# A change to a kernel

A Trainium2 kernel in raw Bass. Each change is traced through the code before it is run; then its result is given, and at the end why.

## The inputs

From the reference program:

~~~python
D_MODEL = 1024
BATCH = 1
SEQ = 256
DEPTH = 1
MEM_LEN = 256
MOBA_HEADS = D_MODEL // 128
MOBA_HEAD_DIM = 64
MOBA_WIDTH = MOBA_HEADS * MOBA_HEAD_DIM
MOBA_BLOCK = 256
MOBA_TOPK = 3
MOBA_Q_CHUNK = 32
GLA_HEADS = 4
GLA_VAL_DIM = (D_MODEL // 2) // GLA_HEADS
GLA_KEY_DIM = GLA_VAL_DIM // 2
GLA_K_WIDTH = GLA_HEADS * GLA_KEY_DIM
GLA_V_WIDTH = GLA_HEADS * GLA_VAL_DIM
GLA_GATE_RANK = 16
GLA_GATE_TEMP = 16.0
GLA_CHUNK = 64
MIX_WIDTH = MOBA_WIDTH + GLA_V_WIDTH
IN_SPLITS = (MOBA_WIDTH, MOBA_WIDTH, MOBA_WIDTH, GLA_K_WIDTH, GLA_K_WIDTH, GLA_V_WIDTH, GLA_V_WIDTH, GLA_GATE_RANK)
IN_WIDTH = 3 * MOBA_WIDTH + 2 * GLA_K_WIDTH + 2 * GLA_V_WIDTH + GLA_GATE_RANK
XATTN_HEADS = 4
XATTN_HEAD_DIM = D_MODEL // XATTN_HEADS
D_FF = 4 * D_MODEL
LN_EPS = 1e-5
RMS_EPS = 1e-6
DEEPNORM_ALPHA = (2.0 * DEPTH) ** 0.25
DEEPNORM_BETA = (8.0 * DEPTH) ** -0.25
kernel_name = "hymba_moba_gla_deepnorm_layer"
_drawn_inputs = setup_inputs
def setup_inputs(seed: int = 0) -> dict:
    key = jax.random.key(seed)
    ks = jax.random.split(key, 32)
    f32 = jnp.float32
    def nrm(k, shape, fan_in, gain=1.0):
        return jax.random.normal(k, shape, f32) * (gain * fan_in ** -0.5)
    L = DEPTH
    b = DEEPNORM_BETA
    in_gains = (1.0, 1.0, b, 1.0, 1.0, b, 1.0, 1.0)
    pieces = [nrm(ks[10 + i], (L, D_MODEL, w), D_MODEL, g) for i, (w, g) in enumerate(zip(IN_SPLITS, in_gains))]
    w_in = jnp.concatenate(pieces, axis=-1)
    xkv = jnp.concatenate([nrm(ks[20], (L, D_MODEL, D_MODEL), D_MODEL), nrm(ks[21], (L, D_MODEL, D_MODEL), D_MODEL, b)], axis=-1)
    return {
        "x": jax.random.normal(ks[0], (BATCH, SEQ, D_MODEL), f32),
        "mem": jax.random.normal(ks[1], (BATCH, MEM_LEN, D_MODEL), f32),
        "w_in": w_in,
        "w_gate_up": nrm(ks[2], (L, GLA_GATE_RANK, GLA_K_WIDTH), GLA_GATE_RANK),
        "b_gate": 0.1 * jax.random.normal(ks[3], (L, GLA_K_WIDTH), f32),
        "gla_norm_g": 1.0 + 0.02 * jax.random.normal(ks[4], (L, GLA_VAL_DIM), f32),
        "w_mix_o": nrm(ks[5], (L, MIX_WIDTH, D_MODEL), MIX_WIDTH, b),
        "ln1_g": 1.0 + 0.02 * jax.random.normal(ks[6], (L, D_MODEL), f32),
        "ln1_b": 0.02 * jax.random.normal(ks[7], (L, D_MODEL), f32),
        "w_xq": nrm(ks[8], (L, D_MODEL, D_MODEL), D_MODEL),
        "w_xkv": xkv,
        "w_xo": nrm(ks[9], (L, D_MODEL, D_MODEL), D_MODEL, b),
        "ln2_g": 1.0 + 0.02 * jax.random.normal(ks[22], (L, D_MODEL), f32),
        "ln2_b": 0.02 * jax.random.normal(ks[23], (L, D_MODEL), f32),
        "w_ff1": nrm(ks[24], (L, D_MODEL, D_FF), D_MODEL, b),
        "w_ff2": nrm(ks[25], (L, D_FF, D_MODEL), D_FF, b),
        "ln3_g": 1.0 + 0.02 * jax.random.normal(ks[26], (L, D_MODEL), f32),
        "ln3_b": 0.02 * jax.random.normal(ks[27], (L, D_MODEL), f32),
    }
def setup_inputs(seed=0):
    import zlib
    import numpy as np
    out = dict(_drawn_inputs(seed))
    spreads = {}
    factors = {'w_gate_up': 2.839,
     'b_gate': 7.089,
     'gla_norm_g': 25.296,
     'ln1_g': 2.716,
     'ln1_b': 2.861,
     'ln2_g': 7.664,
     'ln2_b': 7.863,
     'ln3_g': 7.821,
     'ln3_b': 8.73}
    for name, (base, spread) in spreads.items():
        noise = np.random.default_rng([zlib.crc32(name.encode()), seed]).standard_normal(out[name].shape)
        drawn = base * np.exp(spread * noise) if base else spread * noise
        out[name] = __import__('jax').numpy.asarray(drawn.astype(out[name].dtype))
    for name, factor in factors.items():
        out[name] = (out[name] * factor).astype(out[name].dtype)
    return out
~~~

## The kernel

This version passes the check below. Parts that the changes do not touch are left out, as marked.

~~~python
from contextlib import ExitStack
import numpy as np
import concourse.bass as bass
from concourse import mybir
D = 1024
S = 256
P = 128
HA, DA = 8, 64
HG, DK, DV = 4, 64, 128
CHUNK = 64
RANK = 16
HX, DX = 4, 256
F = 4 * D
GATE_TEMP = 16.0
LN_EPS, RMS_EPS = 1e-5, 1e-6
ALPHA = 2.0 ** 0.25
QA, KA, VA, QG, KG, VG, RG, GL = 0, 512, 1024, 1536, 1792, 2048, 2560, 3072
LEVELS = [64, 32, 16, 8, 4, 2, 1]
SLOPES = [2.0 ** (-8.0 * (h + 1) / HA) for h in range(HA)]
MASKED = -1e36
C_ID, C_DIST, C_MASK = 0, P, P + 3 * P
N_CONST = C_MASK + len(LEVELS) * P
G = 8
# ... lines 24 to 34 left out
CHUNKS = [
# ... lines 36 to 43 left out
N_FRONT = len(CHUNKS)
C_FF1_0, C_FF1_1, C_FF2_0, C_LOOP = N_FRONT, N_FRONT + 1, N_FRONT + 2, N_FRONT + 3
C_LAST = C_LOOP + 2 * (G - 2)
MEM_CHUNK = 6
def unit(chunk, half):
    return 1 + 2 * chunk + half + (chunk >= MEM_CHUNK)
MEM_UNIT = unit(MEM_CHUNK, 0) - 1
RAW = 4
POOL_UNITS = [unit(12, 1)]
def lo_count(u):
    return u + 1 - sum(v <= u for v in POOL_UNITS)
FRONT_FILLS = (
    [("glr", 4), ("qg", 0), ("kg", 1), ("z", 5), ("qa0", 2), ("qa1", 3), ("ka0", 0), ("ka1", 1), ("va0", 2)]
    + [(f"score{h}", 4 + h) for h in range(4)] + [("va1", 3), ("vg0", 0)]
# ... lines 58 to 65 left out
    + [("xq0", 0), ("xq1", 1), ("cs0", 4), ("xq2", 2), ("cs1", 5), ("xq3", 3), ("cs2", 6), ("cpt0", 4), ("cpt1", 5)]
    + [("cs3", 7), ("cpv0", 4), ("cpv1", 5), ("cpt2", 6), ("cpv2", 6)]
    + [("xo00", 0), ("cpt3", 7), ("xo01", 1), ("cpv3", 7), ("xo10", 2), ("xo11", 3)]
    + [("yt00", 4), ("yt01", 5), ("yt10", 6), ("yt11", 7)]
)
FILL = {}
for _name, _bank in FRONT_FILLS:
    FILL[_name] = (_bank, sum(b == _bank for b, _ in FILL.values()))
CHUNK_END = {0: "kg", 1: "qa1", 2: "ka1", 3: "va1", 4: "vg1", 5: "rg1", 6: "xk1", 7: "xk3", 8: "xv01",
             10: "mo11", 11: "xv11", 12: "xq1", 13: "xq3", 15: "xo11"}
ROWS_END = {9: 1, 14: 2, C_FF2_0: 3}
FF_BASE = [sum(b == bank for b, _ in FILL.values()) for bank in range(8)]
def build(nc, x, xT, memT, w_in, w_gate_up, b_gate, gla_norm_g, w_mix_o, ln1_g, ln1_b, w_xq, w_xkv,
          w_xo, ln2_g, ln2_b, w_ff1, w_ff2, ln3_g, ln3_b, consts, out):
    f32, f32r, i32 = mybir.dt.float32, mybir.dt.float32r, mybir.dt.int32
    ALU, ACT, AX = mybir.AluOpType, mybir.ActivationFunctionType, mybir.AxisListType
# ... lines 82 to 84 left out
    with ctx:
        def sb(name, shape, dt=f32):
            return ctx.enter_context(nc.sbuf_tensor(name, shape, dt))
        def sem(name):
            return ctx.enter_context(nc.semaphore(name))
        raw = sb("raw", [P, RAW, 2048])
        w_hi = sb("w_hi", [P, 2, 2, 2048], f32r)
        w_lo = sb("w_lo", [P, 2, 2, 2048], f32r)
        actA_hi = sb("actA_hi", [P, 8, S], f32r)
        actA_lo = sb("actA_lo", [P, 8, S], f32r)
        actB_hi = sb("actB_hi", [P, 8, S], f32r)
        actB_lo = sb("actB_lo", [P, 8, S], f32r)
        X = sb("X", [P, 2, D])
# ... lines 98 to 106 left out
        wglr = sb("wglr", [P, 8, RANK])
        wgu = sb("wgu", [RANK, 256])
        glrT = sb("glrT", [RANK, S])
        bgate = sb("bgate", [P, 2])
        headsel = sb("headsel", [P, 2])
        gnorm = sb("gnorm", [P, DV])
# ... lines 113 to 128 left out
        ident = const[:, C_ID:C_ID + P]
# ... lines 130 to 148 left out
        relu = att[:, 0:1024].rearrange("p (b n) -> p b n", b=2)
        def level_mask(n):
            return const[:, C_MASK + n * P:C_MASK + (n + 1) * P].bitcast(i32)
        bank = [ctx.enter_context(nc.psum_tensor(f"bank{b}", [P, 512], f32)) for b in range(8)]
        bank_full = [sem(f"bank_full{b}") for b in range(8)]
        bank_free = [sem(f"bank_free{b}") for b in range(8)]
        raw_in = [sem(f"raw_in{r}") for r in range(RAW)]
        hi_done = sem("hi_done")
        lo_done = sem("lo_done")
        pool_lo = sem("pool_lo")
        rows_used = sem("rows_used")
        wglr_in, wgu_in, const_in, small_in, x_in = map(sem, ("wglr_in", "wgu_in", "const_in", "small_in", "x_in"))
        ln_in = [sem(f"ln_in{n}") for n in range(3)]
# ... lines 162 to 174 left out
        sq_done, hid_hi, hid_lo = map(sem, ("sq_done", "hid_hi", "hid_lo"))
        def wait_full(eng, name):
            b, before = FILL[name]
            eng.wait_ge(bank_full[b], before + 1)
            return bank[b]
        def freed(name):
            return bank_free[FILL[name][0]]
        def wait_out(eng, name):
            b, before = FILL[name]
            eng.wait_ge(bank_free[b], before + 1)
        def wait_lo(eng, u):
            if u in POOL_UNITS:
                eng.wait_ge(pool_lo, POOL_UNITS.index(u) + 1)
            else:
                eng.wait_ge(lo_done, lo_count(u))
        def half_view(u):
            return raw[:, u % RAW, :]
        block = ctx.enter_context(nc.Block())
        @block.sync
        def _(sp):
            def chunk_source(c, half):
                name, kind, at = CHUNKS[c]
                w = weights[name]
                if kind == "cols":
                    return w[half * 512:(half + 1) * 512, at:at + 512].rearrange("(a p) n -> p a n", p=P)
                return w[at + half * 256:at + (half + 1) * 256, :].rearrange("(a p) n -> p a n", p=P)
            def load(u, src, tiles):
                if u >= RAW:
                    wait_lo(sp, u - RAW)
                if u == RAW:
                    sp.wait_ge(bank_full[FILL["glr"][0]], 1)
                sp.dma_start(half_view(u).rearrange("p (a n) -> p a n", a=tiles), src).then_inc(raw_in[u % RAW], 16)
            def load_chunk(c):
                for half in range(2):
                    load(unit(c, half), chunk_source(c, half), 4 if CHUNKS[c][1] == "cols" else 2)
            def load_ln(n):
                g, b = ln_rows[n]
                sp.dma_start(lng, g.partition_broadcast(P)).then_inc(ln_in[n], 16)
                sp.dma_start(lnb, b.partition_broadcast(P)).then_inc(ln_in[n], 16)
            load(0, xT.rearrange("(a p) s -> p a s", p=P), 8)
            sp.dma_start(wglr[:], w_in[:, GL:GL + RANK].rearrange("(a p) n -> p a n", p=P)).then_inc(wglr_in, 16)
            sp.dma_start(wgu[:], w_gate_up).then_inc(wgu_in, 16)
            sp.dma_start(bgate[:], b_gate).then_inc(small_in, 16)
            sp.dma_start(gnorm[:], gla_norm_g.partition_broadcast(P)).then_inc(small_in, 16)
            load_chunk(0)
            sp.dma_start(const[:], consts).then_inc(const_in, 16)
            for c in range(1, 6):
                load_chunk(c)
            load(MEM_UNIT, memT.rearrange("(a p) s -> p a s", p=P), 8)
            load_chunk(6)
            sp.dma_start(X[:], x.rearrange("(t p) n -> p t n", p=P)).then_inc(x_in, 16)
            load_chunk(7)
            load_chunk(8)
# ... lines 228 to 234 left out
            def load_ff1(u, g):
                sp.dma_start(raw[:, u % RAW, :].rearrange("p (a n) -> p a n", a=4),
                             ff1_src[u % 2][:, :, bass.ds(g * 512, 512)]).then_inc(raw_in[u % RAW], 16)
            def load_ff2(u, g):
                sp.dma_start(raw[:, u % RAW, :].rearrange("p (a n) -> p a n", a=2),
                             w_ff2[bass.ds(g * 512 + (u % 2) * 256, 256), :].rearrange("(a p) n -> p a n", p=P))\
                    .then_inc(raw_in[u % RAW], 16)
# ... lines 242 to 272 left out
        def _(pool):
# ... lines 274 to 315 left out
            for n in range(3):
                if n == 1:
                    for k, u in enumerate(POOL_UNITS):
                        pool.wait_ge(hi_done, u + 1)
                        pool.tensor_tensor(w_lo[:, 0, 1, :], half_view(u), w_hi[:, 0, 1, :].bitcast(f32), ALU.subtract)\
                            .then_inc(pool_lo, 1)
                for t in range(2):
# ... lines 323 to 325 left out
        @block.scalar
        def _(act):
            def hi(u, dst, chunk=None):
                act.wait_ge(raw_in[u % RAW], 16 * (u // RAW + 1))
                if chunk is not None and chunk >= 2:
                    before = chunk - 2
                    if before in ROWS_END:
                        act.wait_ge(rows_used, ROWS_END[before])
                    elif before in CHUNK_END:
                        wait_full(act, CHUNK_END[before])
                    else:
                        b = 2 * (before - C_FF1_0) + 1
                        act.wait_ge(bank_full[b], FF_BASE[b] + 1)
                act.copy(dst, half_view(u)).then_inc(hi_done, 1)
            def hi_half(c, half):
                hi(unit(c, half), w_hi[:, c % 2, half, :], c)
            def evacuate(name, dst, scale=None):
                b = wait_full(act, name)
                if scale is None:
                    return act.copy(dst, b[:, :]).then_inc(freed(name), 1)
                return act.mul(dst, b[:, :], scale).then_inc(freed(name), 1)
            hi(0, actA_hi[:].rearrange("p a s -> p (a s)"))
            hi_half(0, 0)
            act.wait_ge(bank_full[FILL["glr"][0]], 1)
            act.copy(glrT[:], bank[4][0:RANK, 0:S]).then_inc(freed("glr"), 1)
            hi_half(0, 1)
            hi_half(1, 0)
            hi_half(1, 1)
            evacuate("qg", qgT, DK ** -0.5)
            evacuate("kg", kgT)
# ... lines 356 to 374 left out
            def transposed(h):
                b = wait_full(act, f"pt{h}")
                act.copy(probsT[:, h * 384:(h + 1) * 384], b[:, 0:384]).then_inc(freed(f"pt{h}"), 1)
# ... lines 378 to 392 left out
            evacuate("vg1", vg[:, 1, :])
            for h in range(4):
                transposed(h)
            act.wait_ge(raw_in[MEM_UNIT % RAW], 16 * (MEM_UNIT // RAW + 1))
            hi(MEM_UNIT, actB_hi[:].rearrange("p a s -> p (a s)"))
            hi_half(6, 0)
            def exp_r(t):
                b = wait_full(act, f"rg{t}")
                act.activation(sg[:, t, :], b[:, :], ACT.Exp, scale=-1.0).then_inc(expr_done, 1)
# ... lines 402 to 417 left out
            def decay(n):
                act.wait_ge(expo_done, n + 1)
                act.activation(expo[n % 2], expo[n % 2], ACT.Exp, scale=1.0 / GATE_TEMP).then_inc(decay_done, 1)
            def memk(n):
                evacuate(f"xk{n}", memkT[:, 2 * n:2 * n + 2, :].rearrange("p m s -> p (m s)"))
# ... lines 423 to 457 left out
            def xpose(n, name):
                t, c = divmod(n % 4, 2)
                b = wait_full(act, name)
                act.copy(actA_hi[:, 4 * c:4 * c + 4, t * P:(t + 1) * P],
                         b[:, :].rearrange("p (m s) -> p m s", m=4)).then_inc(xT_hi, 1)
# ... lines 463 to 470 left out
            def cq(h):
                evacuate(f"xq{h}", cqT[:, 2 * h:2 * h + 2, :].rearrange("p m s -> p (m s)"))
# ... lines 473 to 480 left out
            def cT(h):
                evacuate(f"cpt{h}", cprobsT[:, h, :, :].rearrange("p m s -> p (m s)"))
            def cross(h):
                b = wait_full(act, f"cpv{h}")
                act.copy(actB_hi[:, 2 * h:2 * h + 2, :], b[:, :].rearrange("p (m s) -> p m s", m=2)).then_inc(cross_hi, 1)
# ... lines 486 to 507 left out
            hi_half(C_FF1_0, 0)
            hi_half(C_FF1_0, 1)
            hi_half(C_FF1_1, 0)
            for n, name in enumerate(("yt00", "yt01", "yt10", "yt11")):
                xpose(4 + n, name)
            def relus(g2, f, use):
                b = 2 * g2 + f
                act.wait_ge(bank_full[b], use)
                act.activation(relu[:, f, :], bank[b][:, :], ACT.Relu).then_inc(bank_free[b], 1)
            def hid(g2, f, n):
                act.wait_ge(sq_done, n)
                act.copy(actB_hi[:, 4 * g2 + 2 * f:4 * g2 + 2 * f + 2, :],
                         relu[:, f, :].rearrange("p (m s) -> p m s", m=2)).then_inc(hid_hi, 1)
            def hi_loop(k, half, i):
                u = unit(C_LOOP + k, half)
                act.wait_ge(raw_in[u % RAW], i * 32 + 16 * (u // RAW + 1))
                if k % 2:
                    act.wait_ge(rows_used, i * 2 + (3 + k // 2))
                else:
                    act.wait_ge(bank_full[2 * (k // 2) - 1], i + (FF_BASE[2 * (k // 2) - 1] + 2))
                act.copy(w_hi[:, (C_LOOP + k) % 2, half, :], raw[:, u % RAW, :]).then_inc(hi_done, 1)
            for g in range(2):
                if g == 0:
                    hi_half(C_FF1_1, 1)
                if g == 1:
                    act.wait_ge(hid_lo, 1)
                relus(g, 0, FF_BASE[2 * g] + 1)
                if g == 1:
                    hi_half(C_FF2_0, 1)
                hid(g, 0, 2 * g + 1)
                if g == 1:
                    act.wait_ge(hid_lo, 2)
                relus(g, 1, FF_BASE[2 * g + 1] + 1)
                hi_half(C_FF2_0 + g, 0)
                hid(g, 1, 2 * g + 2)
            hi_half(C_LOOP, 1)
            with act.Fori(0, G // 2 - 1) as i:
                for g in range(2):
                    n = 4 + 2 * g
                    hi_loop(2 * g + 1, 0, i)
                    act.wait_ge(hid_lo, i * 4 + (n - 1))
                    relus(g, 0, i + (FF_BASE[2 * g] + 2))
                    hi_loop(2 * g + 1, 1, i)
                    hid(g, 0, i * 4 + (n + 1))
                    act.wait_ge(hid_lo, i * 4 + n)
                    relus(g, 1, i + (FF_BASE[2 * g + 1] + 2))
                    hi_loop(2 * g + 2, 0, i)
                    hid(g, 1, i * 4 + (n + 2))
                    hi_loop(2 * g + 2, 1, i)
        @block.vector
        def _(dve):
            chain = [0]
            def link(ins):
                chain[0] += 1
                ins.then_inc(dve_link, 1)
                dve.wait_ge(dve_link, chain[0])
            def lo(u, dst, hi_part):
                dve.wait_ge(hi_done, u + 1)
                dve.tensor_tensor(dst, half_view(u), hi_part.bitcast(f32), ALU.subtract).then_inc(lo_done, 1)
            def lo_half(c, half):
                lo(unit(c, half), w_lo[:, c % 2, half, :], w_hi[:, c % 2, half, :])
            flat = "p a s -> p (a s)"
            lo(0, actA_lo[:].rearrange(flat), actA_hi[:].rearrange(flat))
            lo_half(0, 0)
            lo_half(0, 1)
            lo_half(1, 0)
            lo_half(1, 1)
            dve.wait_ge(small_in, 32)
            b = wait_full(dve, "z")
            for f in range(2):
# ... lines 578 to 638 left out
                def last(c):
                    return cv[:, :, c, CHUNK - 1:CHUNK].to_broadcast([P, 2, CHUNK])
# ... lines 641 to 734 left out
            def layer_norm(n, t, banks):
                halves = [X[:, t, c * 512:(c + 1) * 512] for c in range(2)]
                for v, (b, full, free) in zip(halves, banks):
                    dve.wait_ge(full[0], full[1])
                    dve.scalar_tensor_tensor(v, v, ALPHA, b[:, :], ALU.mult, ALU.add).then_inc(free, 1)
                for c, (v, (b, full, free)) in enumerate(zip(halves, banks)):
                    dve.wait_ge(free, full[1])
                    dve.bn_stats(stats[:, n, t, c, :], v).then_inc(dve_link, 1)
                chain[0] += 2
                dve.wait_ge(dve_link, chain[0])
                link(dve.bn_aggr(mv[:, n, t, :], stats[:, n, t, :, :].rearrange("p c k -> p (c k)")))
                dve.tensor_scalar(vareps[:, n, t, :], mv[:, n, t, 1:2], LN_EPS, None, ALU.add).then_inc(var_done, 1)
                dve.wait_ge(ln_in[n], 32)
                for c, v in enumerate(halves):
                    dve.scalar_tensor_tensor(v, v, mv[:, n, t, 0:1], lng[:, c * 512:(c + 1) * 512],
                                             ALU.subtract, ALU.mult).then_inc(dve_link, 1)
                chain[0] += 2
                dve.wait_ge(rstd_done, 2 * n + t + 1)
                for c, v in enumerate(halves):
                    dve.wait_ge(dve_link, chain[0] - 1 + c)
                    dve.scalar_tensor_tensor(v, v, rstd[:, n, t, :], lnb[:, c * 512:(c + 1) * 512],
                                             ALU.mult, ALU.add).then_inc(ln_done, 1)
            def front_banks(t, name):
                return [(bank[FILL[f"{name}{t}{c}"][0]],
                         (bank_full[FILL[f"{name}{t}{c}"][0]], FILL[f"{name}{t}{c}"][1] + 1),
                         freed(f"{name}{t}{c}")) for c in range(2)]
            def xpose(n, name):
                t, c = divmod(n % 4, 2)
                b = wait_full(dve, name)
                dve.wait_ge(xT_hi, n + 1)
                sl = (slice(None), slice(4 * c, 4 * c + 4), slice(t * P, (t + 1) * P))
                dve.tensor_tensor(actA_lo[sl], b[:, :].rearrange("p (m s) -> p m s", m=4),
                                  actA_hi[sl].bitcast(f32), ALU.subtract).then_inc(freed(name), 1)
# ... lines 768 to 788 left out
            def cross(h):
                b = wait_full(dve, f"cpv{h}")
                dve.wait_ge(cross_hi, h + 1)
                dve.tensor_tensor(actB_lo[:, 2 * h:2 * h + 2, :], b[:, :].rearrange("p (m s) -> p m s", m=2),
                                  actB_hi[:, 2 * h:2 * h + 2, :].bitcast(f32), ALU.subtract)\
                    .then_inc(freed(f"cpv{h}"), 1)
# ... lines 795 to 811 left out
            cross(3)
            lo_half(C_FF1_0, 0)
            lo_half(C_FF1_0, 1)
            layer_norm(1, 0, front_banks(0, "xo"))
            layer_norm(1, 1, front_banks(1, "xo"))
            xpose(4, "yt00")
            xpose(5, "yt01")
            xpose(6, "yt10")
            xpose(7, "yt11")
            lo_half(C_FF1_1, 0)
            def square(g2, f, n):
                dve.wait_ge(bank_free[2 * g2 + f], n)
                dve.tensor_tensor(relu[:, f, :], relu[:, f, :], relu[:, f, :], ALU.mult).then_inc(sq_done, 1)
            def hid(g2, f, n):
                dve.wait_ge(hid_hi, n)
                sl = (slice(None), slice(4 * g2 + 2 * f, 4 * g2 + 2 * f + 2), slice(None))
                dve.tensor_tensor(actB_lo[sl], relu[:, f, :].rearrange("p (m s) -> p m s", m=2),
                                  actB_hi[sl].bitcast(f32), ALU.subtract).then_inc(hid_lo, 1)
            def lo_loop(k, half, i):
                c = C_LOOP + k
                u = unit(c, half)
                dve.wait_ge(hi_done, i * 8 + (u + 1))
                dve.tensor_tensor(w_lo[:, c % 2, half, :], raw[:, u % RAW, :], w_hi[:, c % 2, half, :].bitcast(f32),
                                  ALU.subtract).then_inc(lo_done, 1)
            for g in range(2):
                if g == 0:
                    lo_half(C_FF1_1, 1)
                square(g, 0, FF_BASE[2 * g] + 1)
                if g == 1:
                    lo_half(C_FF2_0, 1)
                hid(g, 0, 2 * g + 1)
                square(g, 1, FF_BASE[2 * g + 1] + 1)
                lo_half(C_FF2_0 + g, 0)
                hid(g, 1, 2 * g + 2)
            lo_half(C_LOOP, 1)
            with dve.Fori(0, G // 2 - 1) as i:
                for g in range(2):
                    n = 4 + 2 * g
                    lo_loop(2 * g + 1, 0, i)
                    square(g, 0, i + (FF_BASE[2 * g] + 2))
                    lo_loop(2 * g + 1, 1, i)
                    hid(g, 0, i * 4 + (n + 1))
                    square(g, 1, i + (FF_BASE[2 * g + 1] + 2))
                    lo_loop(2 * g + 2, 0, i)
                    hid(g, 1, i * 4 + (n + 2))
                    lo_loop(2 * g + 2, 1, i)
# ... lines 858 to 861 left out
        def _(pe):
            def begin(name):
                b, before = FILL[name]
                if before:
                    pe.wait_ge(bank_free[b], before)
                return bank[b]
            def full(name):
                return bank_full[FILL[name][0]]
            def three(dst, stat, mov, start, stop):
                pe.matmul(dst, stat[0], mov[0], start=start, stop=False)
                pe.matmul(dst, stat[0], mov[1], start=False, stop=False)
                return pe.matmul(dst, stat[1], mov[0], start=False, stop=stop)
            def weight(c, k, a, b):
                return [w[:, c % 2, k // 4, (k % 4) * 512 + a:(k % 4) * 512 + b] for w in (w_hi, w_lo)]
            def weight_rows(c, k, a, b):
                return [w[:, c % 2, k // 2, (k % 2) * 1024 + a:(k % 2) * 1024 + b] for w in (w_hi, w_lo)]
            A, B = (actA_hi, actA_lo), (actB_hi, actB_lo)
# ... lines 879 to 889 left out
            def tokens(c, t, src, name, midway=None):
                b = begin(name)
                for k in range(8):
                    if t == 0 and k % 4 == 0:
                        wait_lo(pe, unit(c, k // 4))
                    if k == 4 and midway is not None:
                        midway()
                    i = three(b[:, :], [a[:, k, t * P:(t + 1) * P] for a in src], weight(c, k, 0, 512), k == 0, k == 7)
                i.then_inc(full(name), 1)
            def rows(c, part, src, names, base, after=None):
                for t in range(2):
                    for n in range(2):
                        b = begin(names[2 * t + n]) if part == 0 else bank[FILL[names[2 * t + n]][0]]
                        for k in range(4):
                            if t == 0 and n == 0 and k % 2 == 0:
                                wait_lo(pe, unit(c, k // 2))
                            i = three(b[:, :], [a[:, base + k, t * P:(t + 1) * P] for a in src],
                                      weight_rows(c, k, n * 512, (n + 1) * 512), part == 0 and k == 0,
                                      part == 1 and k == 3)
                        if part == 1:
                            i.then_inc(full(names[2 * t + n]), 1)
                        elif t == 1 and n == 1:
                            i.then_inc(rows_used, 1)
                        if after is not None:
                            after(2 * t + n)
            b = begin("glr")
            pe.wait_ge(raw_in[0], 16)
            pe.wait_ge(wglr_in, 16)
            for k in range(8):
                i = pe.matmul(b[0:RANK, 0:S], wglr[:, k, :], raw[:, 0, k * S:(k + 1) * S], start=k == 0, stop=k == 7)
            i.then_inc(full("glr"), 1)
            wait_lo(pe, 0)
            banks = [begin("qg"), begin("kg")]
            for half in range(2):
                wait_lo(pe, unit(0, half))
                for m in range(4):
                    dst = banks[m // 2][:, (m % 2) * S:(m % 2 + 1) * S]
                    for k in range(4 * half, 4 * half + 4):
                        stat, mov = weight(0, k, m * P, (m + 1) * P), (actA_hi[:, k, :], actA_lo[:, k, :])
                        pe.matmul(dst, stat[0], mov[0], start=k == 0 and m % 2 == 0, stop=False, skip_group_check=True)
                        pe.matmul(dst, stat[0], mov[1], start=False, stop=False, skip_group_check=True)
                        i = pe.matmul(dst, stat[1], mov[0], start=False, stop=k == 7, skip_group_check=True)
                    if half == 1 and m % 2 == 1:
                        i.then_inc(full(("qg", "kg")[m // 2]), 1)
            b = begin("z")
            wait_out(pe, "glr")
            pe.wait_ge(wgu_in, 16)
            for f in range(2):
# ... lines 938 to 1048 left out
            def transpose_x(n, t, name):
                for c in range(2):
                    b = begin(f"{name}{t}{c}")
                    pe.wait_ge(ln_done, 4 * n + 2 * t + c + 1)
                    for m in range(4):
                        i = pe.transpose(b[:, m * P:(m + 1) * P], X[:, t, (4 * c + m) * P:(4 * c + m + 1) * P], ident)
                    i.then_inc(full(f"{name}{t}{c}"), 1)
# ... lines 1056 to 1081 left out
            def normed(name):
                return lambda c: [wait_out(pe, f"{name}{t}{c}") for t in range(2)]
# ... lines 1084 to 1106 left out
            wait_out(pe, "cpv3")
            rows(15, 1, B, xo, 4)
            transpose_x(1, 0, "yt")
            transpose_x(1, 1, "yt")
            def ff1(g2, par, lo_need, free_need, ready=None):
                for f in range(2):
                    b = bank[2 * g2 + f]
                    pe.wait_ge(bank_free[2 * g2 + f], free_need[f])
                    for m in range(2):
                        for k in range(8):
                            if f == 0 and m == 0 and k % 4 == 0:
                                pe.wait_ge(lo_done, lo_need[k // 4])
                                if ready is not None:
                                    ready(k // 4)
                            i = three(b[:, m * S:(m + 1) * S],
                                      [w[:, par, k // 4, (k % 4) * 512 + (2 * f + m) * P:(k % 4) * 512 + (2 * f + m + 1) * P]
                                       for w in (w_hi, w_lo)], [a[:, k, :] for a in A], k == 0, k == 7)
                    i.then_inc(bank_full[2 * g2 + f], 1)
            def ff2(g2, par, lo_need, hid_need, first=False, last=False):
                pe.wait_ge(hid_lo, hid_need)
                for t in range(2):
                    for n in range(2):
                        b = bank[4 + 2 * t + n]
                        if first:
                            pe.wait_ge(bank_free[4 + 2 * t + n], FF_BASE[4 + 2 * t + n])
                        for k in range(4):
                            if t == 0 and n == 0 and k % 2 == 0:
                                pe.wait_ge(lo_done, lo_need[k // 2])
                            i = three(b[:, :], [a[:, 4 * g2 + k, t * P:(t + 1) * P] for a in B],
                                      [w[:, par, k // 2, (k % 2) * 1024 + n * 512:(k % 2) * 1024 + (n + 1) * 512]
                                       for w in (w_hi, w_lo)], first and k == 0, last and k == 3)
                        if last:
                            i.then_inc(bank_full[4 + 2 * t + n], 1)
                if not last:
                    i.then_inc(rows_used, 1)
            def need(c):
                return [lo_count(unit(c, half)) for half in range(2)]
            for g in range(2):
                ff1(g, (C_FF1_0 + g) % 2, need(C_FF1_0 + g), [FF_BASE[2 * g + f] for f in range(2)],
                    ready=normed("yt") if g == 0 else None)
            ff2(0, C_FF2_0 % 2, need(C_FF2_0), 2, first=True)
            with pe.Fori(0, G // 2 - 1) as i:
                for g in range(2):
                    c = C_LOOP + 2 * g
                    ff1(g, c % 2, [i * 8 + n for n in need(c)],
                        [i + (FF_BASE[2 * g + f] + 1) for f in range(2)])
                    ff2(1 - g, (c + 1) % 2, [i * 8 + n for n in need(c + 1)], i * 4 + (4 + 2 * g))
            ff2(1, C_LAST % 2, need(C_LAST), 2 * G, last=True)
def kernel(**inputs):
    import concourse.bacc as bacc
    from concourse.bass_utils import run_bass_kernel_spmd
    names = ["x", "xT", "memT", "w_in", "w_gate_up", "b_gate", "gla_norm_g", "w_mix_o", "ln1_g", "ln1_b",
             "w_xq", "w_xkv", "w_xo", "ln2_g", "ln2_b", "w_ff1", "w_ff2", "ln3_g", "ln3_b"]
    laid = {n: np.asarray(a)[0] for n, a in inputs.items()}
    laid["b_gate"] = laid["b_gate"].reshape(2, P).T
    laid["xT"], laid["memT"] = laid["x"].T, laid["mem"].T
    arrays = {f"in_{n}": np.ascontiguousarray(laid[n]) for n in names}
    arrays["in_consts"] = shape_constants()
    nc = bacc.Bacc("TRN2", target_bir_lowering=False, num_devices=1)
    args = {n: nc.dram_tensor(f"in_{n}", arrays[f"in_{n}"].shape, mybir.dt.float32, kind="ExternalInput").ap()
            for n in names + ["consts"]}
    out = nc.dram_tensor("out", (S, D), mybir.dt.float32, kind="ExternalOutput").ap()
    build(nc, out=out, **args)
    result = run_bass_kernel_spmd(nc, [arrays], core_ids=[0]).results[0]["out"]
    return result.reshape(1, S, D)
~~~

## The check

Each version is built for the chip and then run in the instruction-level simulator with its race detector on. The run must end, and the outputs must be finite and agree with the reference within bounds. A version can fail by a data race, a semaphore race, a deadlock, NaN or inf, wrong values, a read of memory that it has not written, or a refusal by the build. The simulator fills memory that was never written with NaN and refuses most reads of bytes that still belong to an earlier tile.

## Change 1, to the kernel above

~~~diff
--- before.py
+++ after.py
@@ -50,8 +50,13 @@
 MEM_UNIT = unit(MEM_CHUNK, 0) - 1
 RAW = 4
 POOL_UNITS = [unit(12, 1)]
+EARLY = 3
+def hi_count(u):
+    return u + 1 - EARLY
 def lo_count(u):
-    return u + 1 - sum(v <= u for v in POOL_UNITS)
+    return u + 1 - EARLY - sum(v <= u for v in POOL_UNITS)
+def raw_count(u):
+    return 16 * (u // RAW + (u % RAW >= EARLY))
 FRONT_FILLS = (
     [("glr", 4), ("qg", 0), ("kg", 1), ("z", 5), ("qa0", 2), ("qa1", 3), ("ka0", 0), ("ka1", 1), ("va0", 2)]
     + [(f"score{h}", 4 + h) for h in range(4)] + [("va1", 3), ("vg0", 0)]
@@ -66,13 +71,13 @@
     + [("xq0", 0), ("xq1", 1), ("cs0", 4), ("xq2", 2), ("cs1", 5), ("xq3", 3), ("cs2", 6), ("cpt0", 4), ("cpt1", 5)]
     + [("cs3", 7), ("cpv0", 4), ("cpv1", 5), ("cpt2", 6), ("cpv2", 6)]
     + [("xo00", 0), ("cpt3", 7), ("xo01", 1), ("cpv3", 7), ("xo10", 2), ("xo11", 3)]
-    + [("yt00", 4), ("yt01", 5), ("yt10", 6), ("yt11", 7)]
+    + [("yt00", 4), ("yt01", 5), ("hid0", 0), ("yt10", 6), ("yt11", 7), ("hid1", 1), ("ht0", 4), ("ht1", 5)]
 )
 FILL = {}
 for _name, _bank in FRONT_FILLS:
     FILL[_name] = (_bank, sum(b == _bank for b, _ in FILL.values()))
 CHUNK_END = {0: "kg", 1: "qa1", 2: "ka1", 3: "va1", 4: "vg1", 5: "rg1", 6: "xk1", 7: "xk3", 8: "xv01",
-             10: "mo11", 11: "xv11", 12: "xq1", 13: "xq3", 15: "xo11"}
+             10: "mo11", 11: "xv11", 12: "xq1", 13: "xq3", 15: "xo11", C_FF1_0: "hid1"}
 ROWS_END = {9: 1, 14: 2, C_FF2_0: 3}
 FF_BASE = [sum(b == bank for b, _ in FILL.values()) for bank in range(8)]
 def build(nc, x, xT, memT, w_in, w_gate_up, b_gate, gla_norm_g, w_mix_o, ln1_g, ln1_b, w_xq, w_xkv,
@@ -155,6 +160,8 @@
         raw_in = [sem(f"raw_in{r}") for r in range(RAW)]
         hi_done = sem("hi_done")
         lo_done = sem("lo_done")
+        early_in = [sem(f"early_in{n}") for n in range(2 * EARLY)]
+        early_hi, early_lo = sem("early_hi"), sem("early_lo")
         pool_lo = sem("pool_lo")
         rows_used = sem("rows_used")
         wglr_in, wgu_in, const_in, small_in, x_in = map(sem, ("wglr_in", "wgu_in", "const_in", "small_in", "x_in"))
@@ -182,11 +189,15 @@
         def wait_out(eng, name):
             b, before = FILL[name]
             eng.wait_ge(bank_free[b], before + 1)
-        def wait_lo(eng, u):
-            if u in POOL_UNITS:
+        def wait_lo(eng, u, piece=1):
+            if u < EARLY:
+                eng.wait_ge(early_lo, 2 * u + piece + 1)
+            elif u in POOL_UNITS:
                 eng.wait_ge(pool_lo, POOL_UNITS.index(u) + 1)
             else:
                 eng.wait_ge(lo_done, lo_count(u))
+        def early(act_part, w_part):
+            return [act_part[:].rearrange("p a s -> p (a s)"), w_part[:, 0, 0, :], w_part[:, 0, 1, :]]
         def half_view(u):
             return raw[:, u % RAW, :]
         block = ctx.enter_context(nc.Block())
@@ -211,14 +222,15 @@
                 g, b = ln_rows[n]
                 sp.dma_start(lng, g.partition_broadcast(P)).then_inc(ln_in[n], 16)
                 sp.dma_start(lnb, b.partition_broadcast(P)).then_inc(ln_in[n], 16)
-            load(0, xT.rearrange("(a p) s -> p a s", p=P), 8)
-            sp.dma_start(wglr[:], w_in[:, GL:GL + RANK].rearrange("(a p) n -> p a n", p=P)).then_inc(wglr_in, 16)
-            sp.dma_start(wgu[:], w_gate_up).then_inc(wgu_in, 16)
-            sp.dma_start(bgate[:], b_gate).then_inc(small_in, 16)
-            sp.dma_start(gnorm[:], gla_norm_g.partition_broadcast(P)).then_inc(small_in, 16)
-            load_chunk(0)
+            for u in range(EARLY):
+                src = xT.rearrange("(a p) s -> p a s", p=P) if u == 0 else chunk_source(0, u - 1)
+                tiles = src.shape[1] // 2
+                for piece in range(2):
+                    sp.dma_start(raw[:, u, piece * 1024:(piece + 1) * 1024].rearrange("p (a n) -> p a n", a=tiles),
+                                 src[:, piece * tiles:(piece + 1) * tiles, :]).then_inc(early_in[2 * u + piece], 16)
+            load_chunk(1)
             sp.dma_start(const[:], consts).then_inc(const_in, 16)
-            for c in range(1, 6):
+            for c in range(2, 6):
                 load_chunk(c)
             load(MEM_UNIT, memT.rearrange("(a p) s -> p a s", p=P), 8)
             load_chunk(6)
@@ -316,7 +328,7 @@
             for n in range(3):
                 if n == 1:
                     for k, u in enumerate(POOL_UNITS):
-                        pool.wait_ge(hi_done, u + 1)
+                        pool.wait_ge(hi_done, hi_count(u))
                         pool.tensor_tensor(w_lo[:, 0, 1, :], half_view(u), w_hi[:, 0, 1, :].bitcast(f32), ALU.subtract)\
                             .then_inc(pool_lo, 1)
                 for t in range(2):
@@ -326,7 +338,7 @@
         @block.scalar
         def _(act):
             def hi(u, dst, chunk=None):
-                act.wait_ge(raw_in[u % RAW], 16 * (u // RAW + 1))
+                act.wait_ge(raw_in[u % RAW], raw_count(u))
                 if chunk is not None and chunk >= 2:
                     before = chunk - 2
                     if before in ROWS_END:
@@ -334,8 +346,7 @@
                     elif before in CHUNK_END:
                         wait_full(act, CHUNK_END[before])
                     else:
-                        b = 2 * (before - C_FF1_0) + 1
-                        act.wait_ge(bank_full[b], FF_BASE[b] + 1)
+                        act.wait_ge(bank_full[3], FF_BASE[3] + 1)
                 act.copy(dst, half_view(u)).then_inc(hi_done, 1)
             def hi_half(c, half):
                 hi(unit(c, half), w_hi[:, c % 2, half, :], c)
@@ -344,12 +355,18 @@
                 if scale is None:
                     return act.copy(dst, b[:, :]).then_inc(freed(name), 1)
                 return act.mul(dst, b[:, :], scale).then_inc(freed(name), 1)
-            hi(0, actA_hi[:].rearrange("p a s -> p (a s)"))
-            hi_half(0, 0)
-            act.wait_ge(bank_full[FILL["glr"][0]], 1)
+            act.dma_start(wglr[:], w_in[:, GL:GL + RANK].rearrange("(a p) n -> p a n", p=P)).then_inc(wglr_in, 16)
+            act.dma_start(wgu[:], w_gate_up).then_inc(wgu_in, 16)
+            act.dma_start(bgate[:], b_gate).then_inc(small_in, 16)
+            act.dma_start(gnorm[:], gla_norm_g.partition_broadcast(P)).then_inc(small_in, 16)
+            for u, whole in enumerate(early(actA_hi, w_hi)):
+                for piece in range(2):
+                    act.wait_ge(early_in[2 * u + piece], 16)
+                    act.copy(whole[:, piece * 1024:(piece + 1) * 1024], raw[:, u, piece * 1024:(piece + 1) * 1024])\
+                        .then_inc(early_hi, 1)
+            hi_half(1, 0)
+            wait_full(act, "glr")
             act.copy(glrT[:], bank[4][0:RANK, 0:S]).then_inc(freed("glr"), 1)
-            hi_half(0, 1)
-            hi_half(1, 0)
             hi_half(1, 1)
             evacuate("qg", qgT, DK ** -0.5)
             evacuate("kg", kgT)
@@ -393,7 +410,6 @@
             evacuate("vg1", vg[:, 1, :])
             for h in range(4):
                 transposed(h)
-            act.wait_ge(raw_in[MEM_UNIT % RAW], 16 * (MEM_UNIT // RAW + 1))
             hi(MEM_UNIT, actB_hi[:].rearrange("p a s -> p (a s)"))
             hi_half(6, 0)
             def exp_r(t):
@@ -508,8 +524,6 @@
             hi_half(C_FF1_0, 0)
             hi_half(C_FF1_0, 1)
             hi_half(C_FF1_1, 0)
-            for n, name in enumerate(("yt00", "yt01", "yt10", "yt11")):
-                xpose(4 + n, name)
             def relus(g2, f, use):
                 b = 2 * g2 + f
                 act.wait_ge(bank_full[b], use)
@@ -520,37 +534,46 @@
                          relu[:, f, :].rearrange("p (m s) -> p m s", m=2)).then_inc(hid_hi, 1)
             def hi_loop(k, half, i):
                 u = unit(C_LOOP + k, half)
-                act.wait_ge(raw_in[u % RAW], i * 32 + 16 * (u // RAW + 1))
+                act.wait_ge(raw_in[u % RAW], i * 32 + raw_count(u))
                 if k % 2:
                     act.wait_ge(rows_used, i * 2 + (3 + k // 2))
                 else:
-                    act.wait_ge(bank_full[2 * (k // 2) - 1], i + (FF_BASE[2 * (k // 2) - 1] + 2))
+                    act.wait_ge(bank_full[k - 1], i + (FF_BASE[k - 1] + k // 2))
                 act.copy(w_hi[:, (C_LOOP + k) % 2, half, :], raw[:, u % RAW, :]).then_inc(hi_done, 1)
-            for g in range(2):
-                if g == 0:
-                    hi_half(C_FF1_1, 1)
-                if g == 1:
-                    act.wait_ge(hid_lo, 1)
-                relus(g, 0, FF_BASE[2 * g] + 1)
-                if g == 1:
-                    hi_half(C_FF2_0, 1)
-                hid(g, 0, 2 * g + 1)
-                if g == 1:
-                    act.wait_ge(hid_lo, 2)
-                relus(g, 1, FF_BASE[2 * g + 1] + 1)
-                hi_half(C_FF2_0 + g, 0)
-                hid(g, 1, 2 * g + 2)
+            def first_relu(t):
+                wait_full(act, f"hid{t}")
+                act.activation(relu[:, t, :], bank[FILL[f"hid{t}"][0]][:, :], ACT.Relu).then_inc(freed(f"hid{t}"), 1)
+            def first_hid(t):
+                b = wait_full(act, f"ht{t}")
+                act.copy(actB_hi[:, 0:4, t * P:(t + 1) * P], b[:, :].rearrange("p (m s) -> p m s", m=4))\
+                    .then_inc(hid_hi, 1)
+            xpose(4, "yt00")
+            xpose(5, "yt01")
+            hi_half(C_FF1_1, 1)
+            xpose(6, "yt10")
+            xpose(7, "yt11")
+            first_relu(0)
+            first_relu(1)
+            hi_half(C_FF2_0, 0)
+            first_hid(0)
+            first_hid(1)
+            relus(1, 0, FF_BASE[2] + 1)
+            hi_half(C_FF2_0, 1)
+            hid(1, 0, 3)
+            relus(1, 1, FF_BASE[3] + 1)
+            hi_half(C_LOOP, 0)
+            hid(1, 1, 4)
             hi_half(C_LOOP, 1)
             with act.Fori(0, G // 2 - 1) as i:
                 for g in range(2):
                     n = 4 + 2 * g
                     hi_loop(2 * g + 1, 0, i)
-                    act.wait_ge(hid_lo, i * 4 + (n - 1))
-                    relus(g, 0, i + (FF_BASE[2 * g] + 2))
+                    act.wait_ge(hid_lo, i * 4 + (n - 3))
+                    relus(g, 0, i + (FF_BASE[2 * g] + 1 + g))
                     hi_loop(2 * g + 1, 1, i)
                     hid(g, 0, i * 4 + (n + 1))
-                    act.wait_ge(hid_lo, i * 4 + n)
-                    relus(g, 1, i + (FF_BASE[2 * g + 1] + 2))
+                    act.wait_ge(hid_lo, i * 4 + (n - 2))
+                    relus(g, 1, i + (FF_BASE[2 * g + 1] + 1 + g))
                     hi_loop(2 * g + 2, 0, i)
                     hid(g, 1, i * 4 + (n + 2))
                     hi_loop(2 * g + 2, 1, i)
@@ -562,14 +585,17 @@
                 ins.then_inc(dve_link, 1)
                 dve.wait_ge(dve_link, chain[0])
             def lo(u, dst, hi_part):
-                dve.wait_ge(hi_done, u + 1)
+                dve.wait_ge(hi_done, hi_count(u))
                 dve.tensor_tensor(dst, half_view(u), hi_part.bitcast(f32), ALU.subtract).then_inc(lo_done, 1)
             def lo_half(c, half):
                 lo(unit(c, half), w_lo[:, c % 2, half, :], w_hi[:, c % 2, half, :])
             flat = "p a s -> p (a s)"
-            lo(0, actA_lo[:].rearrange(flat), actA_hi[:].rearrange(flat))
-            lo_half(0, 0)
-            lo_half(0, 1)
+            for u, (whole, hi_part) in enumerate(zip(early(actA_lo, w_lo), early(actA_hi, w_hi))):
+                for piece in range(2):
+                    cut = slice(piece * 1024, (piece + 1) * 1024)
+                    dve.wait_ge(early_hi, 2 * u + piece + 1)
+                    dve.tensor_tensor(whole[:, cut], raw[:, u, cut], hi_part[:, cut].bitcast(f32), ALU.subtract)\
+                        .then_inc(early_lo, 1)
             lo_half(1, 0)
             lo_half(1, 1)
             dve.wait_ge(small_in, 32)
@@ -812,13 +838,6 @@
             cross(3)
             lo_half(C_FF1_0, 0)
             lo_half(C_FF1_0, 1)
-            layer_norm(1, 0, front_banks(0, "xo"))
-            layer_norm(1, 1, front_banks(1, "xo"))
-            xpose(4, "yt00")
-            xpose(5, "yt01")
-            xpose(6, "yt10")
-            xpose(7, "yt11")
-            lo_half(C_FF1_1, 0)
             def square(g2, f, n):
                 dve.wait_ge(bank_free[2 * g2 + f], n)
                 dve.tensor_tensor(relu[:, f, :], relu[:, f, :], relu[:, f, :], ALU.mult).then_inc(sq_done, 1)
@@ -830,28 +849,46 @@
             def lo_loop(k, half, i):
                 c = C_LOOP + k
                 u = unit(c, half)
-                dve.wait_ge(hi_done, i * 8 + (u + 1))
+                dve.wait_ge(hi_done, i * 8 + hi_count(u))
                 dve.tensor_tensor(w_lo[:, c % 2, half, :], raw[:, u % RAW, :], w_hi[:, c % 2, half, :].bitcast(f32),
                                   ALU.subtract).then_inc(lo_done, 1)
-            for g in range(2):
-                if g == 0:
-                    lo_half(C_FF1_1, 1)
-                square(g, 0, FF_BASE[2 * g] + 1)
-                if g == 1:
-                    lo_half(C_FF2_0, 1)
-                hid(g, 0, 2 * g + 1)
-                square(g, 1, FF_BASE[2 * g + 1] + 1)
-                lo_half(C_FF2_0 + g, 0)
-                hid(g, 1, 2 * g + 2)
+            def first_square(t):
+                wait_out(dve, f"hid{t}")
+                dve.tensor_tensor(relu[:, t, :], relu[:, t, :], relu[:, t, :], ALU.mult).then_inc(sq_done, 1)
+            def first_hid(t):
+                b = wait_full(dve, f"ht{t}")
+                dve.wait_ge(hid_hi, t + 1)
+                dve.tensor_tensor(actB_lo[:, 0:4, t * P:(t + 1) * P], b[:, :].rearrange("p (m s) -> p m s", m=4),
+                                  actB_hi[:, 0:4, t * P:(t + 1) * P].bitcast(f32), ALU.subtract)\
+                    .then_inc(freed(f"ht{t}"), 1)
+            layer_norm(1, 0, front_banks(0, "xo"))
+            xpose(4, "yt00")
+            xpose(5, "yt01")
+            layer_norm(1, 1, front_banks(1, "xo"))
+            xpose(6, "yt10")
+            xpose(7, "yt11")
+            lo_half(C_FF1_1, 0)
+            first_square(0)
+            lo_half(C_FF1_1, 1)
+            first_square(1)
+            lo_half(C_FF2_0, 0)
+            first_hid(0)
+            first_hid(1)
+            square(1, 0, FF_BASE[2] + 1)
+            lo_half(C_FF2_0, 1)
+            hid(1, 0, 3)
+            square(1, 1, FF_BASE[3] + 1)
+            lo_half(C_LOOP, 0)
+            hid(1, 1, 4)
             lo_half(C_LOOP, 1)
             with dve.Fori(0, G // 2 - 1) as i:
                 for g in range(2):
                     n = 4 + 2 * g
                     lo_loop(2 * g + 1, 0, i)
-                    square(g, 0, i + (FF_BASE[2 * g] + 2))
+                    square(g, 0, i + (FF_BASE[2 * g] + 1 + g))
                     lo_loop(2 * g + 1, 1, i)
                     hid(g, 0, i * 4 + (n + 1))
-                    square(g, 1, i + (FF_BASE[2 * g + 1] + 2))
+                    square(g, 1, i + (FF_BASE[2 * g + 1] + 1 + g))
                     lo_loop(2 * g + 2, 0, i)
                     hid(g, 1, i * 4 + (n + 2))
                     lo_loop(2 * g + 2, 1, i)
@@ -913,23 +950,25 @@
                         if after is not None:
                             after(2 * t + n)
             b = begin("glr")
-            pe.wait_ge(raw_in[0], 16)
             pe.wait_ge(wglr_in, 16)
             for k in range(8):
+                if k % 4 == 0:
+                    pe.wait_ge(early_in[k // 4], 16)
                 i = pe.matmul(b[0:RANK, 0:S], wglr[:, k, :], raw[:, 0, k * S:(k + 1) * S], start=k == 0, stop=k == 7)
             i.then_inc(full("glr"), 1)
-            wait_lo(pe, 0)
             banks = [begin("qg"), begin("kg")]
-            for half in range(2):
-                wait_lo(pe, unit(0, half))
+            for piece in range(4):
+                if piece % 2 == 0:
+                    wait_lo(pe, 0, piece // 2)
+                wait_lo(pe, 1 + piece // 2, piece % 2)
                 for m in range(4):
                     dst = banks[m // 2][:, (m % 2) * S:(m % 2 + 1) * S]
-                    for k in range(4 * half, 4 * half + 4):
+                    for k in range(2 * piece, 2 * piece + 2):
                         stat, mov = weight(0, k, m * P, (m + 1) * P), (actA_hi[:, k, :], actA_lo[:, k, :])
                         pe.matmul(dst, stat[0], mov[0], start=k == 0 and m % 2 == 0, stop=False, skip_group_check=True)
                         pe.matmul(dst, stat[0], mov[1], start=False, stop=False, skip_group_check=True)
                         i = pe.matmul(dst, stat[1], mov[0], start=False, stop=k == 7, skip_group_check=True)
-                    if half == 1 and m % 2 == 1:
+                    if piece == 3 and m % 2 == 1:
                         i.then_inc(full(("qg", "kg")[m // 2]), 1)
             b = begin("z")
             wait_out(pe, "glr")
@@ -1107,8 +1146,20 @@
             wait_out(pe, "cpv3")
             rows(15, 1, B, xo, 4)
             transpose_x(1, 0, "yt")
-            transpose_x(1, 1, "yt")
-            def ff1(g2, par, lo_need, free_need, ready=None):
+            wait_out(pe, "yt00")
+            wait_out(pe, "yt01")
+            tokens(C_FF1_0, 0, A, "hid0", midway=lambda: transpose_x(1, 1, "yt"))
+            wait_out(pe, "yt10")
+            wait_out(pe, "yt11")
+            tokens(C_FF1_0, 1, A, "hid1")
+            def transpose_hidden():
+                for t in range(2):
+                    b = begin(f"ht{t}")
+                    pe.wait_ge(sq_done, t + 1)
+                    for m in range(4):
+                        i = pe.transpose(b[:, m * P:(m + 1) * P], relu[:, t, m * P:(m + 1) * P], ident)
+                    i.then_inc(full(f"ht{t}"), 1)
+            def ff1(g2, par, lo_need, free_need, between=None):
                 for f in range(2):
                     b = bank[2 * g2 + f]
                     pe.wait_ge(bank_free[2 * g2 + f], free_need[f])
@@ -1116,14 +1167,15 @@
                         for k in range(8):
                             if f == 0 and m == 0 and k % 4 == 0:
                                 pe.wait_ge(lo_done, lo_need[k // 4])
-                                if ready is not None:
-                                    ready(k // 4)
                             i = three(b[:, m * S:(m + 1) * S],
                                       [w[:, par, k // 4, (k % 4) * 512 + (2 * f + m) * P:(k % 4) * 512 + (2 * f + m + 1) * P]
                                        for w in (w_hi, w_lo)], [a[:, k, :] for a in A], k == 0, k == 7)
                     i.then_inc(bank_full[2 * g2 + f], 1)
-            def ff2(g2, par, lo_need, hid_need, first=False, last=False):
-                pe.wait_ge(hid_lo, hid_need)
+                    if f == 0 and between is not None:
+                        between()
+            def ff2(g2, par, lo_need, hid_need=None, first=False, last=False):
+                if not first:
+                    pe.wait_ge(hid_lo, hid_need)
                 for t in range(2):
                     for n in range(2):
                         b = bank[4 + 2 * t + n]
@@ -1141,17 +1193,15 @@
                     i.then_inc(rows_used, 1)
             def need(c):
                 return [lo_count(unit(c, half)) for half in range(2)]
-            for g in range(2):
-                ff1(g, (C_FF1_0 + g) % 2, need(C_FF1_0 + g), [FF_BASE[2 * g + f] for f in range(2)],
-                    ready=normed("yt") if g == 0 else None)
-            ff2(0, C_FF2_0 % 2, need(C_FF2_0), 2, first=True)
+            ff1(1, C_FF1_1 % 2, need(C_FF1_1), [FF_BASE[2], FF_BASE[3]], between=transpose_hidden)
+            ff2(0, C_FF2_0 % 2, need(C_FF2_0), first=True)
             with pe.Fori(0, G // 2 - 1) as i:
                 for g in range(2):
                     c = C_LOOP + 2 * g
                     ff1(g, c % 2, [i * 8 + n for n in need(c)],
-                        [i + (FF_BASE[2 * g + f] + 1) for f in range(2)])
-                    ff2(1 - g, (c + 1) % 2, [i * 8 + n for n in need(c + 1)], i * 4 + (4 + 2 * g))
-            ff2(1, C_LAST % 2, need(C_LAST), 2 * G, last=True)
+                        [i + (FF_BASE[2 * g + f] + g) for f in range(2)])
+                    ff2(1 - g, (c + 1) % 2, [i * 8 + n for n in need(c + 1)], i * 4 + (2 + 2 * g))
+            ff2(1, C_LAST % 2, need(C_LAST), 2 * G - 2, last=True)
 def kernel(**inputs):
     import concourse.bacc as bacc
     from concourse.bass_utils import run_bass_kernel_spmd
~~~

### Trace

1. The diff, in order.
   - Constants: `EARLY = 3`, `hi_count`, `lo_count`, `raw_count` re-base counts on `hi_done`, `lo_done`, `raw_in`.
   - Fills: `hid0` (bank 0), `hid1` (bank 1), `ht0` (bank 4), `ht1` (bank 5); `CHUNK_END[16]="hid1"`, taking `C_FF1_0` as 16.
   - Semaphores `early_in[0..5]`, `early_hi`, `early_lo`; `wait_lo` gains `piece`; helper `early`.
   - SP: units 0 to 2 load in halves; the four small loads move to the scalar queue.
   - Pool: `hi_count`.
   - Scalar: half copies, `glr` evacuation moved, duplicate `MEM_UNIT` wait dropped, new feed-forward order with `first_relu`, `first_hid`.
   - Vector: half subtractions, `first_square`, `first_hid`, `layer_norm` interleaved with `xpose`, loop offsets.
   - PE: `glr`, `qg`/`kg` by pieces, group 0 of FF1 through `tokens`, `transpose_hidden`, new needs in `ff1` and `ff2`.

2. Re-based counts: do they match the increments? Units 0, 1, 2 no longer touch `hi_done` or `lo_done`. Unit 3 = unit(1,0) is first: `hi_count(3)` = 1. Unit 27 is the pool unit, so `lo_count(28)` = 29-3-1 = 25, and units 3 to 28 minus one are 25. `raw_count`: slot 3 at u=3 gives 16; slot 0 at u=4 gives 16, its first `raw_in` increment; slot 0 at u=40 gives 160, the tenth. Consistent. The dropped `MEM_UNIT` wait (u=13, old 64) repeated the one inside `hi`, now 48, the third load of slot 1 after the early one.

3. Early loads. xT has 8 tiles, so `tiles` = 4 and 4 x 256 = 1024 columns; chunk halves have 4 tiles, so 2 x 512 = 1024. Each piece has its own semaphore and each wait is the full 16, so completions cannot mix. Scalar waits `early_in[2u+piece]`, copies, raises `early_hi` to 1..6; Vector waits `2 * u + piece + 1` and raises `early_lo` alike. Operands are float32 to float32r copies as before.

4. Are raw slots overwritten early? `load(4)` does `wait_lo(sp, 0)`, which is `early_lo >= 2`, and waits `bank_full[4] >= 1` for the `glr` matmuls reading slot 0. `load(5)` needs 4, `load(6)` 6, `load(7)` `lo_done >= 1`. Every reader is covered.

5. `glr` reads `raw[:, 0, k*S:]`: k=0..3 under `early_in[0]`, k=4..7 under `early_in[1]`, plus `wglr_in`. The small loads issued from ACT are ordinary HWDGE loads, which the Trainium skill's DMA page allows; their waits (`wgu_in`, `small_in` 32) stand.

6. `qg`/`kg`: can a piece be read before its split? Piece 0 waits 1 and 3; piece 1 waits 4; piece 2 waits 2 and 5; piece 3 waits 6. k=0,1 use columns 0..1023 of `w[:,0,0]`; k=4,5 those of `w[:,0,1]`; actA piece 0 holds k=0..3. In each bank `start` falls only on k=0, m even. The Trainium skill's PSUM page says that clears the whole bank's bits, so m odd overwrites at its first matmul and later pieces add. The last matmul, k=7, carries the increment. Correct.

7. Deadlock around yt and `hid0`? PE: `transpose_x(1,0)`, waits on yt00 and yt01, `tokens(16,0)` with `transpose_x(1,1)` at k=4. Vector: lo 34, 35, `layer_norm(1,0)`, xpose 4, 5, `layer_norm(1,1)`, xpose 6, 7. Scalar: hi 34, 35, 36, xpose 4, 5, hi 37, xpose 6, 7. `transpose_x(1,1)` needs `ln_done` 7 and 8, which need xpose 4 and 5 only. Unit 37 needs raw from `lo(33)` and `xo11`, both earlier. No cycle in printed lines. The maker of `rstd_done` is left out; order t=0 then t=1 is unchanged.

8. The interrupted group in bank 0: the transposes go to banks 6 and 7, so no bits of bank 0 are cleared. `begin("hid0")` waits for `xo00` freed by `layer_norm(1,0)`, `begin("hid1")` for `xo01`.

9. Hidden layout: `hid{t}` is tokens by 512 hidden columns; `transpose_hidden` gives, per m, 128 hidden rows by 128 tokens, and `first_hid` places them at `actB[:, 0:4, t*P:]`. Formerly index 2f+m held hidden block 2f+m. Same meaning.

10. `relu` hazards. `first_relu(t)` frees `hid{t}`; `first_square` waits for it; PE waits `sq_done >= t+1`; scalar `first_hid(t)` waits for `ht{t}` full. `relus(1, 0, ...)` overwrites `relu[:,0]` after `first_hid(0)` and (1) after `first_hid(1)`, so PE has read both. Older uses of `att` precede `rows(15)`, on which `hid0` depends.

11. `ff2(0, first=True)` has lost its `hid_lo` wait. Is actB ready? Bank 4 waits `FF_BASE[4]`, now including the `ht0` free after `actB_lo` for t=0; that subtraction waits `hid_hi`. Bank 5 waits the `ht1` free before any t=1 tile. Closed by `pe.wait_ge(bank_free[4 + 2 * t + n], FF_BASE[4 + 2 * t + n])`.

12. Counters through the loop. `hid_hi` and `sq_done` are 2 after group 0; `hid(1,0,3)`, `hid(1,1,4)` bring `hid_lo` to 2. Trip 0: g=0, n=4, scalar waits 1 and 2, PE's `ff2(1)` waits 2; g=1 waits 3 and 4, PE 4. Trip 1 adds 4; after trip 2 `hid_lo` = 14 = `2 * G - 2`. Banks 0 and 1: `relus(0)` waits `FF_BASE+1+i`, free need `FF_BASE+i`; banks 2 and 3 one more, from `ff1(1)` before the loop.

13. Weight slots: chunk 18 waits `hid1`; chunk 19 `bank_full[3] >= FF_BASE[3]+1`; k=1 `rows_used` 3; k=2 bank 1 at `FF_BASE[1]+1`; k=3 `rows_used` 4; k=4 bank 3 at `FF_BASE[3]+2`. Each names the matmuls last reading that slot. Hi and lo orders 36..41 agree.

14. Feed-forward cycle check: Vector lo 36, `first_square(0)`, lo 37, `first_square(1)`, lo 38, `first_hid`. `ff1(1)` f=0 needs lo 36 and 37, then `transpose_hidden` needs `sq_done` 2, all earlier; lo 38 needs `hi(38)`, which follows `first_relu(1)`. The chain runs forward.

15. SP's loop loads and final `layer_norm(2)` calls are in left-out lines and are not judged. The riskiest new access is PE's read of `actB` in the first `ff2`, closed by the bank 4 and 5 free waits. No printed line gives a fault; the forecast is a pass.

Verdict before the run: it passes the check (chance of passing: 88 in 100).

### Result

The version passed the check.

## Why change 1 passed

A near version deadlocked:

~~~text
DeadlockException: Deadlock detected!
simulate(): machine quiescent with 9 timeline(s) still parked — deadlock:
  Core 0: PE waits for DVE, DVE waits for ACT, ACT waits for PE.
  The program has branches, so an instruction said to be still to come may never run.
  Core 0: PE is stuck at I-3054 (EventSemaphore, just before kernel.py:910): bank_free4 (Sem112) is 16 and must be >= 17. DVE I-1302 (TensorScalarPtr, kernel.py:767) would add 1, but comes 30 instructions after I-1242, where DVE is stuck.
[cut]
~~~

From that version to this one (the hunks that bear on the fault; 4 others are left out):

~~~diff
--- before.py
+++ after.py
@@ -863,5 +861,5 @@
                 dve.tensor_tensor(actB_lo[:, 0:4, t * P:(t + 1) * P], b[:, :].rearrange("p (m s) -> p m s", m=4),
                                   actB_hi[:, 0:4, t * P:(t + 1) * P].bitcast(f32), ALU.subtract)\
-                    .then_inc(hid_lo, 1)
+                    .then_inc(freed(f"ht{t}"), 1)
             layer_norm(1, 0, front_banks(0, "xo"))
             xpose(4, "yt00")
@@ -1176,6 +1174,7 @@
                     if f == 0 and between is not None:
                         between()
-            def ff2(g2, par, lo_need, hid_need, first=False, last=False):
-                pe.wait_ge(hid_lo, hid_need)
+            def ff2(g2, par, lo_need, hid_need=None, first=False, last=False):
+                if not first:
+                    pe.wait_ge(hid_lo, hid_need)
                 for t in range(2):
                     for n in range(2):
~~~

The easiest place to break is the wait at the head of the first second-layer pass: `pe.wait_ge(bank_free[4 + 2 * t + n], FF_BASE[4 + 2 * t + n])`. `FF_BASE` counts every entry of `FRONT_FILLS`, and the change adds `("ht0", 4)` and `("ht1", 5)`, so banks 4 and 5 each owe one more release. This version pays it: Vector's `first_hid` ends with `.then_inc(freed(f"ht{t}"), 1)`. The increment comes from the subtraction that writes `actB_lo`, after `hid_hi`, so the same wait also orders `actB` before PE reads it. That lets `ff2` skip its `hid_lo` wait when `first`.

The near version ended that subtraction with `.then_inc(hid_lo, 1)`. The data order was likely kept by `pe.wait_ge(hid_lo, hid_need)`, though the value passed there is not printed, but bank 4 was never released for `ht0`. Its message fits: PE waits for `bank_free4` to reach 17 and it stays at 16. The increment that the message names as still to come is DVE I-1302, likely in the final `layer_norm`, 30 instructions beyond where DVE is stuck. DVE waits for ACT and ACT for PE, likely through the loop's weight copies and `rows_used`.

The rule comes from the code, confirmed by the message: each counted fill needs one release.

On a chip. No chip run of this version is shown, and a pass in the simulator leaves that open.

The trace in hindsight. The forecast was right. Step 11 decided it: it tied the lost `hid_lo` wait to the bank 4 and 5 counts and to the `ht0` and `ht1` releases, which is the near version's fault. Step 12's recounts hold: `hid_lo` ends at 2 + 3 x 4 = 14.

Step 7 is false in "which need xpose 4 and 5 only": `layer_norm(1,1)` also waits for the `xo10` and `xo11` fills, `ln_in[1]` at 32 and `rstd_done` at 4. Its absence of a cycle still holds.

Step 10's "Older uses of `att`" and step 7's `rstd_done` rested on left-out lines, and step 15 left SP's loop loads and the final `layer_norm` calls open. The result settles these for the simulator.

To carry over. When a change adds fills to a list whose per-bank totals serve as wait thresholds, check that each new fill has exactly one increment on that bank's release semaphore; a data-order increment on another semaphore does not count.
